# A change to a kernel

A Trainium2 kernel in Tile. Each change is traced through the code before it is run; then its result is given, and at the end why.

## The inputs

From the reference program:

~~~python
D_MODEL = 1024
BATCH = 1
SEQ = 256
DEPTH = 2
GRID_W = 64
CTX_LEN = 256
N_ATT_HEADS = 4
ATT_HEAD_DIM = 64
ATT_V_DIM = 2 * ATT_HEAD_DIM
QK_WIDTH = N_ATT_HEADS * 2 * ATT_HEAD_DIM
ATT_WIDTH = N_ATT_HEADS * ATT_V_DIM
CONV_WIDTH = D_MODEL // 4
CONV_WIDTH_K = 3
FOURIER_WIDTH = D_MODEL // 4
FOURIER_GROUPS = 4
FOURIER_GROUP_DIM = FOURIER_WIDTH // FOURIER_GROUPS
MIX_WIDTH = ATT_WIDTH + CONV_WIDTH + FOURIER_WIDTH
IN_WIDTH = 2 * QK_WIDTH + ATT_WIDTH + 3 * CONV_WIDTH + FOURIER_WIDTH
SPLITS = (QK_WIDTH, 2 * QK_WIDTH, 2 * QK_WIDTH + ATT_WIDTH,
          2 * QK_WIDTH + ATT_WIDTH + CONV_WIDTH,
          2 * QK_WIDTH + ATT_WIDTH + 2 * CONV_WIDTH,
          2 * QK_WIDTH + ATT_WIDTH + 3 * CONV_WIDTH)
D_FF = 4 * D_MODEL
Q_BLOCK = 128
ROPE_BASE = 10000.0
LN_EPS = 1e-5
RMS_EPS = 1e-5
DEEPNORM_ALPHA = (2 * DEPTH) ** 0.25
DEEPNORM_BETA = (8 * DEPTH) ** -0.25
N_A_LAYERS = DEPTH // 2
N_B_LAYERS = DEPTH - N_A_LAYERS
SSM_WIDTH = D_MODEL
def setup_inputs(seed=0):
    out = dict(first_inputs(seed))
    for name, value in second_inputs(seed + 1).items():
        if name != "x":
            out[name + "_2"] = value
    return out
def setup_inputs(seed=0):
    import zlib
    import numpy as np
    out = dict(_drawn_inputs(seed))
    spreads = {}
    factors = {'b_mod': 2.73,
     'diff_lambda': 3.012,
     'subln_w': 8.0,
     'conv_b': 8.0,
     'a_norm_g_2': 8.0,
     'a_mod_b_2': 8.0,
     'a_A_re_2': 8.0,
     'a_b_glu_2': 8.0,
     'kv_norm_g_2': 8.0,
     'kv_mod_b_2': 8.0,
     'k_norm_g_2': 8.0,
     'b_norm_g_2': 8.0,
     'b_mod_b_2': 7.208,
     'q_norm_g_2': 8.0}
    for name, (base, spread) in spreads.items():
        noise = np.random.default_rng([zlib.crc32(name.encode()), seed]).standard_normal(out[name].shape)
        drawn = base * np.exp(spread * noise) if base else spread * noise
        out[name] = jnp.asarray(drawn.astype(out[name].dtype))
    for name, factor in factors.items():
        out[name] = (out[name] * factor).astype(out[name].dtype)
    return out
~~~

## The kernel

This version passes the check below. Parts that the changes do not touch are left out, as marked.

~~~python
import math
from contextlib import ExitStack
import numpy as np
import concourse.bass as bass
import concourse.tile as tile
from concourse import mybir
from concourse._compat import with_exitstack
F32 = mybir.dt.float32
F32R = mybir.dt.float32r
I32 = mybir.dt.int32
AF = mybir.ActivationFunctionType
OP = mybir.AluOpType
AX = mybir.AxisListType
PSUM = bass.MemoryType.PSUM
DRAM = bass.MemoryType.DRAM
D = 1024
KT = D // 128
N = 256
ALPHA = 4.0 ** 0.25
RAW = 5
AHEAD = 3
# ... lines 22 to 28 stand in the diff
    p = np.arange(128)
    d = p % 64
    inv = (1.0 / (np.float32(10000.0) ** (np.arange(0, 32, 2, dtype=np.float32) / np.float32(32)))).astype(np.float32)
    tok = np.arange(256)
    pos = np.where((d < 32)[:, None], (tok // 64)[None], (tok % 64)[None]).astype(np.float32)
    ang = (pos * inv[d % 16][:, None]).astype(np.float32).astype(np.float64)
    sign = np.where(d % 32 < 16, -1.0, 1.0)[:, None]
    c = {"ident": np.eye(128)}
    c["cos"], c["sin"] = np.cos(ang), np.sin(ang) * sign
    j = np.arange(64)
    a = 2 * np.pi * (np.outer(j, j) % 64) / 64
# ... lines 40 to 42 left out
    a = 2 * np.pi * (np.outer(t, t) % 256) / 256
# ... lines 44 to 63 left out
_GROUPS = (("ident", "sel3", "selq"), ("cos", "sin", "cs64"), ("c256", "s256"), ("hd2", "selh", "tri", "mask"))
# ... lines 65 to 75 left out
def program(ctx: ExitStack, tc: tile.TileContext, A, out, taps=None):
    nc = tc.nc
    V, S, G, T, SP = nc.vector, nc.scalar, nc.gpsimd, nc.tensor, nc.sync
    MU, AD, SU = OP.mult, OP.add, OP.subtract
    const = ctx.enter_context(tc.tile_pool(name="const", bufs=1))
# ... lines 81 to 84 left out
    psum = ctx.enter_context(tc.tile_pool(name="psum", bufs=4, space=PSUM))
    ctx.enter_context(tc.manual_schedule())
    def at(shape, name="at"):
        return psum.tile(shape, F32, name=name, tag="ps", bufs=4)
# ... lines 89 to 92 left out
    def small(name, n, bufs=6, dt=F32):
        return tmp.tile([128, 64], dt, name=name, tag="small", bufs=14)[:, :n]
    def slot(name, dt=F32):
        return act.tile([128, 512], dt, name=name, tag="b")
# ... lines 97 to 105 left out
    def tap(name, tiles, n=None, dst=0):
        if taps is None or name not in taps:
# ... lines 108 to 113 left out
    def run(gen):
        for whole in gen:
            if whole is not False or state["fine"]:
                pump()
    def weave(main, *lanes):
        for _ in main:
            pump()
            for f in lanes:
                next(f, None)
        for f in lanes:
            run(f)
# ... lines 125 to 127 left out
        for _ in range(state["rate"]):
# ... lines 129 to 134 left out
    def chain(*gens):
        for g in gens:
            yield from g
# ... lines 138 to 159 left out
    state = dict(loaded=0, freed=0, split=0, rate=1, ahead=0, hi=(S,), fills=0, fine=False)
    def job(key, w2d, r0, cols, order=(0, 1, 2, 3), place=True, rows=False):
# ... lines 162 to 239 left out
    def parts2(t, ps):
        return [(t[:, a * 256:a * 256 + 256], ps[a]) for a in range(2)]
    w_mod = [A["w_mod"][l] for l in range(2)]
    vgroups, pgroups = [], []
    def build_plan():
        w = {nm: [A[nm][l] for l in range(2)] for nm in ("w_in", "w_out", "w_up", "w_down")}
        def fills(n):
            for _ in range(n):
                plan.extend(pgroups[state["fills"]][1])
                state["fills"] += 1
# ... lines 250 to 263 left out
        def mlp(l):
            us = []
            for g in range(4):
                for j in range(4):
                    nm = "up" if j < 2 else "down"
# ... lines 269 to 271 left out
            for i, u in enumerate(us):
# ... lines 273 to 275 left out
                while l == 0 and vg and 36 - len(vg) < (i - 2) * 1.2:
                    plan.append(vg.pop(0))
# ... lines 278 to 283 left out
        for i in range(8):
            mg.append([Unit(w_mod[0], 512 * h, 2048 + 512 * i) for h in range(2)])
# ... lines 286 to 288 left out
        for nm, m, n, bias, cols in mats:
            for i in range(n):
                c = cols if i < 4 else cols[:1]
                g = (vgroups if nm in ("l1", "a") else pgroups)
                g.append((nm, [Unit(m, 512 * h, 512 * i) for h in range(2)], i, bias, c))
# ... lines 294 to 298 left out
        for j in range(2):
            job(("u", j), A["a_w_in_2"][0], 0, j * 512, rows=(j == 0))
            if j == 0:
                fills(NFILL[2])
        for j in range(2):
            job(("z", j), A["a_w_in_2"][0], 0, 1024 + j * 512)
        fills(NFILL[3])
# ... lines 306 to 309 left out
        kv, wb = A["kv_w_2"], A["b_w_in_2"][0]
        for j in range(2):
            job(("fk", j), kv, 0, j * 512, rows=(j == 0))
            if j == 0:
# ... lines 314 to 319 stand in the diff
            job(("bout", j), A["b_w_out_2"][0], 0, j * 512, rows=(j == 0))
    mq, mg = {}, []
    build_plan()
    C = {}
# ... lines 324 to 332 left out
    ident = C["ident"]
# ... lines 334 to 341 left out
    def vec(b, name, ap, eng=G):
# ... lines 343 to 349 left out
    x0 = [[slot("x0") for _ in range(2)] for _ in range(4)]
# ... lines 351 to 357 left out
    for nm in ("a_A_re_2", "a_A_im_2"):
# ... lines 359 to 367 left out
        for nm in ("ln1_g", "ln1_b", "ln2_g", "ln2_b"):
# ... lines 369 to 372 left out
    for nm in ("a_norm_g_2", "a_mod_b_2", "a_b_glu_2", "kv_norm_g_2", "kv_mod_b_2", "b_norm_g_2", "b_mod_b_2"):
        vec(2, nm, rows(A[nm]))
    for nm in ("k_norm_g_2", "q_norm_g_2"):
        b, o = 1, fill[1]
        a = A[nm] if len(A[nm].shape) == 2 else A[nm].rearrange("(o p) -> o p", o=1)
        for h in range(2):
            G.dma_start(vrow[o:o + 1, b, 64 * h:64 * h + 64], a)
        VI[nm] = (b, o, 1)
        fill[b] += 1
    lam_in = slot("lam_in")
    G.dma_start(lam_in, A["diff_lambda"].rearrange("(o l) f d -> o (l f d)", o=1).to_broadcast([128, 512]))
# ... lines 384 to 387 left out
    def transposed(dst, src, rows_):
        w = src.free_size()
        p = at([128, 128], "pT")
        T.transpose(p[:w, :rows_], src, ident[:rows_, :rows_])
        V.tensor_copy(dst, p[:w, :rows_])
# ... lines 393 to 395 left out
    S.activation(ce, cT, AF.Exp, scale=-1.0)
    V.tensor_scalar(ce, ce, 1.0, None, op0=AD)
# ... lines 398 to 404 left out
    def VT(name):
        b, o, n = VI[name]
        return vT[:, b, o:o + n]
    trans_vec(0)
    ldr = t256("ldr", 128)[:32].rearrange("k (g p) -> k g p", g=2)
    V.tensor_copy(ldr, ld.rearrange("k (g o) -> k g o", o=1).to_broadcast([32, 2, 64]))
    trans_vec(3)
    dt = const.tile([128, 32], F32, name="dt")
    transposed(dt, ldr.rearrange("k g p -> k (g p)"), 32)
# ... lines 414 to 420 stand in the diff
        for h, u in enumerate(units):
            raw = raw_of(u)
            for q in range(4):
# ... lines 424 to 429 stand in the diff
        p8 = at([128, 4, 3], "g8")
        for i in range(4):
# ... lines 432 to 444 stand in the diff
            for s in range(2):
                V.tensor_tensor(mods["l0"][s][:, o:o + 4], p8[:, :, s], VT("b_mod0")[:, o:o + 4], op=AD)
        return gemv(mg[i], out_, True)
    def gemv_lanes(groups, lag=4):
# ... lines 449 to 455 left out
        def end(nm, i, bias, accs):
            p = at([128, 4, 2], "g8")
            for s, a in enumerate(accs):
                for q in range(4):
                    T.matmul(p[:, q, s:s + 1], a[:, q * 128:(q + 1) * 128], ones32[:, 0:1], start=True, stop=True)
            for s in range(len(accs)):
                V.tensor_tensor(mods[nm][s][:, 4 * i:4 * i + 4], p[:, :, s], VT(bias)[:, 4 * i:4 * i + 4], op=AD)
            known[nm] = known.get(nm, 0) + 1
        n = 0
        for nm, units, i, bias, cols in groups:
            accs = [slot("ga") for _ in cols]
            for h, u in enumerate(units):
                while u.raw is None or state["freed"] < plan.index(u) - LAG:
                    yield
                for j in range(4):
                    k = 4 * h + j
                    for a, c in zip(accs, cols):
# ... lines 473 to 479 left out
                    n += len(cols)
# ... lines 481 to 497 left out
        V.tensor_scalar(t, v.bitcast(I32), 1, None, op0=OP.logical_shift_right)
# ... lines 499 to 510 left out
        for _ in rsqrt_steps(dst, v, n):
            pass
    XP = [[const.tile([128, 512], F32, name=f"xT{s}{k}") for k in range(KT // 2)] for s in range(2)]
    XT = [[XP[s][k // 2][:, k % 2 * 256:k % 2 * 256 + 256] for k in range(KT)] for s in range(2)]
    COL = (slice(0, 256), slice(256, 512))
    class Stats:
        def __init__(self, s, sums=True):
# ... lines 518 to 545 left out
        def total_ln(self):
            self.p = self.total()
        def small_ln(self):
# ... lines 549 to 561 left out
        def spread_ln(self):
# ... lines 563 to 569 left out
        def small_rms(self):
# ... lines 571 to 575 left out
        def spread_rms(self):
# ... lines 577 to 580 left out
        for m, (hi, lo, src, sc, sh) in zip(ms, parts):
# ... lines 582 to 590 left out
    def mod_split2(hl, src, k, gp, sh):
        m, hi, lo = t512("m2"), hl[0].two(k), hl[1].two(k)
# ... lines 593 to 604 left out
    class Norm:
        def __init__(self, s, st, keep, mod=None, hl=None, cols=None):
# ... lines 607 to 614 left out
        def pair(self, k):
# ... lines 616 to 631 left out
        for _ in inter(*gens):
            pass
    def inter(*gens):
        gens = list(gens)
        while gens:
            for g in list(gens):
                if next(g, DONE) is DONE:
                    gens.remove(g)
                else:
                    yield
# ... lines 642 to 650 left out
        V.scalar_tensor_tensor(t[0], sc, 1.0, g, op0=AD, op1=MU)
        V.scalar_tensor_tensor(t[1], sc, 1.0, b, op0=AD, op1=MU)
        V.tensor_tensor(t[1], t[1], sh, op=AD)
        return t
    def wide_tiles(n=512):
        if n == 512:
            return [slot("mh", F32R) for _ in range(KT)], [slot("ml", F32R) for _ in range(KT)]
        return Tiles("mh", F32R), Tiles("ml", F32R)
    def transpose_x(j):
        for k in range(4 * j, 4 * j + 4):
            p = at([128, 4, 128], "pT")
            for i in range(4):
                T.transpose(p[:, i, :], x0[i][j][:, (k % 4) * 128:(k % 4) * 128 + 128], ident)
            for s in range(2):
                S.copy(XT[s][k].rearrange("p (a b) -> p a b", a=2), p[:, 2 * s:2 * s + 2, :])
    sc1p = pair8("sc1p")
    M0 = wide_tiles()
    def first_mod(q):
        def out_(p8):
            bias = VT("b_mod0")
            for s in range(2):
                m = mods["l0"][s]
                for j in range(2):
                    c = slice(8 * j + 2 * q, 8 * j + 2 * q + 2)
                    V.tensor_tensor(m[:, c], p8[:, 2 * j:2 * j + 2, s], bias[:, c], op=AD)
                V.tensor_scalar(sc1p[s][:, 2 * q:2 * q + 2], m[:, 8 + 2 * q:10 + 2 * q], 1.0, None, op0=AD)
        yield from gemv(mq[q], out_)
        for k in (2 * q, 2 * q + 1):
            mod_split([(M0[0][k][:, COL[s]], M0[1][k][:, COL[s]], XT[s][k], sc1p[s][:, k:k + 1], mods["l0"][s][:, k:k + 1])
                       for s in range(2)], start=True)
        yield
    def attention(l, heads, q, k, v, streams, sink):
        ntok = 2 * len(streams)
        units = [(h, s, i) for h in heads for s in range(len(streams)) for i in range(2)]
        st = {}
        def scores(u):
# ... lines 687 to 703 stand in the diff
            ex, sm = st[u]
            rc = small("rc", 2)
            V.reciprocal(rc, sm)
            V.tensor_tensor(rc[:, 1:2], rc[:, 1:2], nlam[l], op=MU)
            V.tensor_scalar(ex[1], ex[1], rc[:, 1:2], None, op0=MU)
            V.scalar_tensor_tensor(ex[0], ex[0], rc[:, 0:1], ex[1], op0=MU, op1=SU)
        def turn(u):
            e = st[u][0][0]
            kt = e.free_size() // 128
            pt = at([128, kt, 128], "pT")
            for j in range(kt):
                T.transpose(pt[:, j, :], e[:, j * 128:(j + 1) * 128], ident)
            aT = slot("aT").rearrange("p (a b) -> p a b", a=4)[:, :kt, :]
            S.copy(aT, pt)
            st[u] = aT
        def values(u):
            h, s, i = u
            t = 2 * s + i
            if t == 0:
                st[h] = (slot("o").rearrange("p (a b) -> p a b", a=4), small("ss", 4))
            o, ss = st[h]
            aT, t0 = st.pop(u), streams[s][1].start // 128
            kt = aT.shape[1]
            po = at([128, 128], "po")
            for j in range(kt):
                T.matmul(po, aT[:, j, :], v[t0 + j][:, h * 128:(h + 1) * 128], start=(j == 0), stop=(j == kt - 1))
            S.copy(o[:, t, :], po)
            sq = t256("sqo", 128)
            S.activation(sq, po, AF.Square, accum_out=ss[:, t:t + 1])
        def scale(h):
            o, ss = st[h]
            vv, r = small("ov", 4), small("or", 4)
# ... lines 736 to 767 left out
    def layer(l, mh, ml, first, ns):
# ... lines 769 to 812 left out
        hi, lo = {}, {}
# ... lines 814 to 871 left out
        ALL = slice(0, 512)
        streams = [(COL[0], ALL)] + ([(COL[1], COL[1])] if ns == 2 else [])
        att = lambda heads: attention(l, heads, q, k, v, streams, sink)
        uf = gemm(("uf", l), (mxh, mxl, n, ev_to("f", "u")))
        gg = gemm(("gg", l), (mxh, mxl, n, ev_to("gb", "gc")))
        first(l, ev_q, ev_k, ev_v, att, uf, gg, fourier, conv)
        tap(f"mixh{l}", [hi[i] for i in range(8)])
        tap(f"mixl{l}", [lo[i] for i in range(8)])
        def residual(stats, gate, j, tw_=tw):
            def ev(i, ps):
                m = 4 * j + i
                whole = n == 512 and len(tw_) == 2
                for a in range(2):
                    s, r = (tw_[a], m) if whole else (tw_[0], m + a)
                    V.scalar_tensor_tensor(XT[s][r], ps[:, 256 * a:256 * a + 256] if whole else ps[a],
                                           md[s][:, gate * 8 + r:gate * 8 + r + 1],
                                           XT[s][r], op0=MU, op1=AD)
                    if stats is not None and whole:
                        stats[s].add()
                if stats is not None and not whole:
# ... lines 892 to 895 left out
        H = [[hi[i] for i in range(8)], [lo[i] for i in range(8)]]
        stats = [Stats(s) for s in tw]
        run(gemm(("out", l, 0), (*H, n, residual(stats, 2, 0))))
        M2 = wide_tiles(n)
        g1, b1 = VT(f"ln1_g{l}"), VT(f"ln1_b{l}")
        keep = keep_of(g1, b1, ALPHA)
        norms = [Norm(s, stats[s], keep, mod_of(g1, b1, md[s][:, 32:40], md[s][:, 24:32]), M2) for s in tw]
        boundary(("out", l, 1), [(*cut(H, s), 256, residual(stats, 2, 1, (s,))) for s in tw], norms)
        tap(f"ln1_{l}", XT[0])
        tap(f"ln1_{l}", XT[1], dst=256)
# ... lines 906 to 912 stand in the diff
                def ev(i, ps):
                    m = 4 * j + i
                    r = t512("r")
                    for o, p in ((r, ps),) if c.stop - c.start == 512 else parts2(r, ps):
# ... lines 917 to 923 left out
                    else:
# ... lines 925 to 928 left out
                        for o in range(2):
                            a, b = (t[:, c] for t in hh[m + o])
                            S.copy(a, r[:, o * 256:o * 256 + 256])
# ... lines 932 to 937 left out
            for j in range(2):
                key = ("up", l, g, j)
                if g == 0 and j == 0:
                    start(key, [(*cut(M2, s), 256, ev_up(0, COL[s])) for s in tw], norms)
                else:
                    run(gemm(key, (*M2, n, ev_up(j, slice(0, n)))))
            H = [[hh[i][a] for i in range(8)] for a in range(2)]
            run(gemm(("down", l, g, 0), (*H, n, residual(stats if g == 3 else None, 5, 0))))
            if g < 3:
                run(gemm(("down", l, g, 1), (*H, n, residual(None, 5, 1))))
        if l == 0:
            while known.get("l1", 0) < 12:
                pump()
            m1, M3 = mods["l1"], [wide_tiles(N), wide_tiles(N)]
            mod = [mod_of(g2, b2, m1[s][:, 8:16], m1[s][:, 0:8]) for s in tw]
            keeps = [keep_of(g2, b2, ALPHA), None]
            norms = [Norm(s, stats[s], keeps[s], mod[s], M3[s], slice(0, 256)) for s in tw]
# ... lines 955 to 957 left out
        boundary(("down", l, 3, 1), [(*cut(H, s), 256, residual(stats, 5, 1, (s,))) for s in tw], norms)
        return norms, M3
    def boundary(key, passes, norms):
        g = gemm(key, *passes)
# ... lines 962 to 968 stand in the diff
        state["ahead"], state["hi"] = 0, (S,)
        conv = lambda i: split_weights(jobs[key].first + i + 4)
        next(g)
        a.st.total_ln()
        piece(g)
        all_of(a.st.small_ln())
        conv(1)
        next(g)
        a.st.spread_ln()
        piece(g)
        all_of(a.pair(0))
        conv(2)
        piece(g)
        all_of(a.pair(2))
        conv(3)
        piece(g)
        conv(4)
        for _ in g:
# ... lines 987 to 999 stand in the diff
        b.st.total_ln()
        piece(g)
        all_of(b.st.small_ln(), chain(a.pair(4), a.pair(6)))
        piece(g)
        next(g)
        b.st.spread_ln()
        piece(g)
        all_of(b.pair(0))
        piece(g)
        all_of(b.pair(2))
    def start(key, passes, norms):
        g = gemm(key, *passes)
        if len(passes) == 2:
            norm_along(norms, g)
            for k in (4, 6):
                piece(g)
                all_of(norms[1].pair(k))
        else:
            for k in (2, 4, 6, None):
                piece(g)
                if k:
                    all_of(norms[0].pair(k))
        for _ in g:
            pump()
    sM, sO, sT = ([scratch.tile([128, w], F32, name=f"{nm}{i}") for i in range(4)]
                  for nm, w in (("sM", 2048), ("sO", 2048), ("sT", 1536)))
# ... lines 1026 to 1045 left out
        V.scalar_tensor_tensor(o, a, s, b, op0=o1, op1=o2)
# ... lines 1047 to 1062 left out
        V.tensor_tensor(o, p, e.bitcast(F32), op=MU)
# ... lines 1064 to 1069 left out
        V.tensor_tensor(r2, r, r, op=MU)
        ts(p, r2, -1.9515295891e-4, MU, 8.3321608736e-3, AD)
        V.tensor_tensor(p, p, r2, op=MU)
# ... lines 1073 to 1075 left out
        V.tensor_tensor(p, p, r2, op=MU)
# ... lines 1077 to 1079 left out
        for _ in range(2):
# ... lines 1081 to 1083 left out
        V.tensor_tensor(a, s, s, op=MU)
# ... lines 1085 to 1092 left out
        V.tensor_tensor(x, a_re, dt, op=MU)
        exp_(mag, x)
        yield
        V.tensor_tensor(th, a_im, dt, op=MU)
# ... lines 1097 to 1100 left out
        V.tensor_tensor(br, mag, c1, op=MU)
        V.tensor_tensor(bi, mag, s1, op=MU)
        ts(nr, br, -1.0, AD)
        V.tensor_tensor(den, a_re, a_re, op=MU)
        V.tensor_tensor(x, a_im, a_im, op=MU)
        V.tensor_tensor(den, den, x, op=AD)
        V.reciprocal(den, den)
        yield
        V.tensor_tensor(cr, nr, a_re, op=MU)
        V.tensor_tensor(x, bi, a_im, op=MU)
        V.tensor_tensor(cr, cr, x, op=AD)
        V.tensor_tensor(cr, cr, den, op=MU)
        yield
        V.tensor_tensor(ci, bi, a_re, op=MU)
        V.tensor_tensor(x, nr, a_im, op=MU)
        V.tensor_tensor(ci, ci, x, op=SU)
        V.tensor_tensor(ci, ci, den, op=MU)
        r4 = t32(True)
        V.tensor_tensor(r4, mag, mag, op=MU)
        V.tensor_tensor(r4, r4, r4, op=MU)
# ... lines 1121 to 1129 left out
    def over(t, p0, np_, n, lead=None):
# ... lines 1131 to 1161 left out
        V.tensor_tensor(t1, src, over(s5v[re], p0, 4, 16, 2), op=MU)
        V.tensor_tensor(t2, src, over(s5v[im], p0, 4, 16, 2), op=MU)
        V.tensor_tensor(dst[:, 0], t1[:, 0], t2[:, 1], op=SU)
        V.tensor_tensor(dst[:, 1], t1[:, 1], t2[:, 0], op=AD)
    def s5_group(a):
        p0 = 4 * a
        cn = t256("cn").rearrange("p (j d n) -> p j d n", j=2, d=2)
        for j, nm in enumerate(("a_C_re_2", "a_C_im_2")):
# ... lines 1170 to 1173 left out
        for j, nm in enumerate(("a_B_re_2", "a_B_im_2")):
            v = A[nm].rearrange("b (k g) p c -> (b g) p k c", g=2)
            for g in range(2):
                S.dma_start(bn[64 * g:64 * g + 64, j], v[g][:, p0:p0 + 4, :])
        for _ in range(WAIT):
            yield
        CA = slot("CA").rearrange("p (n j k c) -> p n j k c", n=4, j=2, k=4)
        BA = slot("BA").rearrange("p (n j k c) -> p n j k c", n=4, j=2, k=4)
        B0 = t256("B0").rearrange("p (n j k c) -> p n j k c", n=2, j=2, k=4)
        pc = at([128, 2, 128], "pT")
        for j in range(2):
            T.transpose(pc[:, j, :], cn[:, j].rearrange("p d n -> p (d n)"), ident)
        for j in range(2):
            V.tensor_copy(B0[:, 1, j], bn[:, j])
            p5 = pc[:, j, :].rearrange("p (q g c) -> p q g c", q=4, g=2)
            for h in range(2):
                S.copy(CA[64 * h:64 * h + 64, 0, j], p5[64 * h:64 * h + 64, :, h, :])
        yield
        turn_by(B0[:, 0], B0[:, 1], "cr", "ci", p0)
        yield
        for n in range(4):
            turn_by(BA[:, n], BA[:, n - 1] if n else B0[:, 0], "br", "bi", p0)
            if n < 3:
                turn_by(CA[:, n + 1], CA[:, n], "br", "bi", p0)
            yield
        return CA, BA, B0
    def s5_prepare(a, i, mats):
        CA, BA, B0 = mats
        pp = slice(2 * i, 2 * i + 2)
        cz = [slot("cz") for _ in range(2)]
        G.memset(cz[1], 0.0)
        G.memset(cz[0], 0.0)
        yield
        bz = slot("bz")
# ... lines 1208 to 1217 stand in the diff
        for h in range(2):
            l = slice(64 * h, 64 * h + 64)
            for j in range(2):
                for k in range(2):
                    G.tensor_copy(d[l, k, j, :, h, :], BA[l, 3::-1, j, 2 * i + k, :])
# ... lines 1223 to 1227 left out
        s5["ready"].append((a, i, (cz, bz)))
        yield
    def s5_multiply(a, i, ops, tag):
        cz, bz = ops
        b, o = a // 2, 2 * (a % 2) + i
        p0 = 4 * a + 2 * i
        pi = psum.tile([128, 2, 128], F32, name="pi", tag=tag, bufs=4)
        for k in range(2):
            for j in range(2):
                c = k * 256
                T.matmul(pi[:, k, :], cz[j][:, c + 128:c + 256], cz[j][:, c:c + 128], start=(j == 0), stop=(j == 1))
        pm = psum.tile([128, 4, 128], F32, name="pm", tag=tag, bufs=4)
        for k in range(4):
            T.transpose(pm[:, k, :], bz[:, k * 128:(k + 1) * 128], ident)
        ii = t256("ii").rearrange("p (k n) -> p k n", k=2)
        G.memset(ii, 0.0)
        mz = slot("mz")
# ... lines 1245 to 1255 stand in the diff
            SP.dma_start(sM[b][:, o * 512:(o + 1) * 512], mz)
        s5["evac"].append(evac)
        s5["store"].append(store)
    units = [(a, i) for a in range(8) for i in range(2)]
    s5 = dict(left=len(units), cap=2, ready=[], evac=[], store=[])
    def s5_flow():
        for a, i in units:
            if i == 0:
                mats = yield from s5_group(a)
            yield from s5_prepare(a, i, mats)
            while len(s5["ready"]) >= s5["cap"]:
                yield
    def s5_mult(tag="ps"):
        s5_store()
        if s5["ready"]:
            s5_multiply(*s5["ready"].pop(0), tag)
            s5["left"] -= 1
    def s5_evac():
        while s5["evac"]:
            s5["evac"].pop(0)()
    def s5_store():
        while s5["store"] and not s5["evac"]:
            s5["store"].pop(0)()
    def s5_side(gap):
        while s5["left"]:
            if s5["ready"]:
                for _ in range(gap):
# ... lines 1283 to 1290 left out
    def lambdas():
        for l in range(2):
            dots = const.tile([128, 2], F32, name=f"dots{l}")
            for j in range(2):
                o = l * 256 + j * 128
                sc = small("lam_s", 64)
                V.scalar_tensor_tensor(sc, lam_in[:, o:o + 64], 1.0, lam_in[:, o + 64:o + 128], op0=MU, op1=MU,
                                       accum_out=dots[:, j:j + 1])
# ... lines 1299 to 1308 left out
    def first0(l, ev_q, ev_k, ev_v, att, uf, gg, fourier, conv):
# ... lines 1310 to 1329 left out
        constants(1, "cst1", G)
# ... lines 1331 to 1333 left out
        state["rate"] = 4
        run(gv)
# ... lines 1336 to 1339 left out
        run(qk[0])
        for s in range(2):
            for k in range(KT):
                G.tensor_scalar(XT[s][k], XT[s][k], ALPHA, 0.0, op0=MU, op1=AD)
        state["rate"] = 1
# ... lines 1345 to 1347 left out
        L = chain(qk[1], uf, inter(gg, fourier()))
        next(L)
        next(L)
        weave(att(range(4)), L, chain(*(gemv_l0(i) for i in range(6))), L)
        run(inter(conv(), chain(gemv_l0(6), gemv_l0(7))))
    def first1(l, ev_q, ev_k, ev_v, att, uf, gg, fourier, conv):
        both = [Two(M1[0][a], M1[1][a]) for a in range(2)]
# ... lines 1355 to 1357 left out
        for _ in gq:
            pass
        for i in range(8):
            piece(gk)
            if i < 2:
                all_of(norms[1].pair(4 + 2 * i))
        for _ in gk:
            pass
        run(gemm(("v", 1), (*both, 512, ev_v), tok=True))
# ... lines 1367 to 1373 stand in the diff
            self.a, self.b = a, b
        def __getitem__(self, k):
            return Half(self.a[k], self.b[k])
    class Half:
# ... lines 1378 to 1382 left out
    def mlp_side(l):
        if l:
            side.append(s5_turns())
        else:
            side.append(gemv_lanes(vgroups))
    norms, M1 = layer(0, *M0, first0, 2)
    tap("ln2_0", XT[0])
    norms, _ = layer(1, *M1[0], first1, 1)
    X = XT[0]
    st = Stats(0, sums=False)
    for k in range(0, KT, 2):
        if k:
            all_of(norms[0].pair(k))
        st.add(2)
    tap("ln2_1", X)
    constants(3, "cst1", G)
    def rms_pair(st, sets, keep=None):
        def pair(k):
            t = t512("nx") if keep is None else keep.two(k)
            V.tensor_tensor(in2(t), in2(XP[0][k // 2]), over2(st.R[:, 0, :]), op=MU)
# ... lines 1403 to 1405 left out
        return pair
    def gain_of(g, sc):
        t = pair8("gain")[0]
        V.scalar_tensor_tensor(t, sc, 1.0, g, op0=AD, op1=MU)
        return t
# ... lines 1411 to 1441 stand in the diff
            S.activation(o, p, AF.Tanh, scale=0.5)
        for o, p in parts2(t, ps):
            V.scalar_tensor_tensor(o, o, 1.0, p, op0=AD, op1=MU)
    def ev_z(j):
# ... lines 1446 to 1450 left out
        return t.rearrange("p (a b) -> p a b", b=64)
    def table(src, b, n):
        t = [slot("tab") for _ in range(n)]
        for i in range(n):
# ... lines 1455 to 1461 stand in the diff
        for i in range(8):
            c, w = slice(i * 64, (i + 1) * 64), mm_[i // 2][:, i % 2 * 256:]
            T.matmul(vr[:, c], w[:, :128], u[:, c], start=True, stop=True)
            T.matmul(vi[:, c], w[:, 128:256], u[:, c], start=True, stop=True)
        wr, wi, t1, t2 = (slot(nm) for nm in ("wr", "wi", "t1", "t2"))
        V.tensor_tensor(wr, vr, cos, op=MU)
        V.tensor_tensor(t1, vi, sin, op=MU)
        V.tensor_tensor(wr, wr, t1, op=AD)
        V.tensor_tensor(wi, vi, cos, op=MU)
        V.tensor_tensor(t2, vr, sin, op=MU)
        V.tensor_tensor(wi, wi, t2, op=SU)
        V.tensor_tensor_scan(t1, r4, wr, 0.0, op0=MU, op1=AD)
        yield
        V.tensor_tensor_scan(t2, r4, wi, 0.0, op0=MU, op1=AD)
        so, sj = table(sO, b, 4), table(sI, b, 2)
        sr, si, x1 = slot("sr"), slot("si"), slot("x1")
        G.memset(b3(sr)[:, :, 0:1], 0.0)
        G.memset(b3(si)[:, :, 0:1], 0.0)
        V.tensor_tensor(wr, t1, cos, op=MU)
        V.tensor_tensor(wi, t2, sin, op=MU)
        V.tensor_tensor(b3(sr)[:, :, 1:], b3(wr)[:, :, :63], b3(wi)[:, :, :63], op=SU)
        V.tensor_tensor(x1, t1, sin, op=MU)
        V.tensor_tensor(t2, t2, cos, op=MU)
        V.tensor_tensor(b3(si)[:, :, 1:], b3(x1)[:, :, :63], b3(t2)[:, :, :63], op=AD)
        yield
        py = at([128, 512], "py")
        for i in range(8):
            c, w = slice(i * 64, (i + 1) * 64), so[i // 2][:, i % 2 * 256:]
            T.matmul(py[:, c], sj[i // 4][:, i % 4 * 128:i % 4 * 128 + 128], u[:, c], start=True, stop=False)
            T.matmul(py[:, c], w[:, :128], sr[:, c], start=False, stop=False)
            T.matmul(py[:, c], w[:, 128:256], si[:, c], start=False, stop=True)
        y2 = t512("y2")
        S.activation(y2, py, AF.Square)
        V.tensor_scalar(y2, y2, 0.044715, 1.0, op0=MU, op1=AD)
        V.tensor_tensor(y2, y2, py, op=MU)
# ... lines 1497 to 1508 stand in the diff
    gz = [gemm(("z", j), (*AH, N, ev_z(j))) for j in range(2)]
    yh, yl = wide_tiles(N)
    for k in (2, 4, 6, None):
        piece(gu[0])
        if k:
            all_of(rn(k))
    for _ in gu[0]:
# ... lines 1516 to 1522 stand in the diff
    gh, gl = wide_tiles(N)
    def ev_glu(j):
        def ev(i, ps):
            k, t = 4 * j + i, t512("gl")
            for a in range(2):
                c = slice(a * N, a * N + N)
                S.activation(t[:, c], ps[a], AF.Tanh, bias=hb[:, k + a:k + a + 1], scale=0.5)
# ... lines 1530 to 1533 left out
    for j in range(2):
        run(gemm(("glu", j), (yh, yl, N, ev_glu(j))))
    def residual2(st, gate, j):
        def ev(i, ps):
            for a in range(2):
                k = 4 * j + i + a
                V.scalar_tensor_tensor(X[k], ps[a], gate[:, k:k + 1], X[k], op0=MU, op1=AD)
            if st is not None:
                st.add(2)
        return ev
    st = Stats(0, sums=False)
    mk, mb = mods["kv"][0], mods["b"][0]
    gk_, gq_ = gain_of(VT("kv_norm_g_2"), mk[:, 8:16]), gain_of(VT("b_norm_g_2"), mb[:, 8:16])
    gains = {}
    for nm, f in (("k_norm_g_2", 1.0), ("q_norm_g_2", 0.125)):
        gains[nm] = const.tile([128, 1], F32, name=f"gain_{nm}")
        V.tensor_scalar(gains[nm], VT(nm), f, None, op0=MU)
# ... lines 1551 to 1555 left out
    G.dma_start(wf, kv_w[:, 2048:2064].rearrange("(k p) n -> p k n", p=128))
    G.dma_start(fb, A["kv_f_bias_2"].rearrange("(o n) -> o n", o=1).to_broadcast([128, 16]))
    split(wfh, wfl, wf)
    for j in range(2):
        run(gemm(("aout", j), (gh, gl, N, residual2(st, md[:, 16:24], j))))
    tap("xa", X)
# ... lines 1562 to 1568 stand in the diff
        for k in range(0, KT, 2):
            mod_split2(QH, xn.two(k), k, gq_, mb)
            yield
    def forget():
        ls = tmp.tile([128, 2, 16], F32, name="ls", bufs=1)
        la = tmp.tile([128, 2, 16], F32, name="la", bufs=1)
        pf = at([128, 2, 16], "pf")
        for t in range(2):
            c = slice(t * 128, (t + 1) * 128)
# ... lines 1578 to 1583 left out
        V.tensor_tensor(la, la, ls, op=OP.min)
        S.activation(la, la, AF.Exp)
        S.activation(la, la, AF.Ln, bias=1.0)
        V.scalar_tensor_tensor(ls, ls, 0.0, la, op0=OP.min, op1=SU)
# ... lines 1588 to 1590 left out
        pc = at([128, 2, 16], "pc")
# ... lines 1592 to 1597 left out
        pF = at([16, 2, 128], "pT")
        for t in range(2):
            T.transpose(pF[:, t, :], Fc[:, t, :], ident)
# ... lines 1601 to 1604 left out
        Fd = scratch.tile([16, 2, N], F32, name="Fd")
# ... lines 1606 to 1615 left out
    def heads(key, hl, dst, gain):
        j = key[1]
        raws, sqs = [], []
        def ev(i, ps):
            r, s = slot("hr"), slot("hs")
            for (o, p), q in zip(parts2(r, ps), (s[:, :N], s[:, N:])):
                S.copy(o, p)
                S.activation(q, p, AF.Square)
            for a in range(2):
                raws.append(r[:, a * N:a * N + N])
                sqs.append(s[:, a * N:a * N + N])
        def post():
            pr = at([128, N], "pr")
            for i in range(4):
                T.matmul(pr[32 * i:32 * i + 32, :], C["hd2"], sqs[i], start=True, stop=True, tile_position=(0, 32 * i))
            va, r = t256("va"), t256("ro")
            V.tensor_scalar(va, pr, 1.0 / 64, 1e-6, op0=MU, op1=AD)
            rsqrt(r, va, N)
            yield
            for i in range(4):
                pb = at([128, N], "pR")
                T.matmul(pb, C["selh"][:, i * 128:(i + 1) * 128], r, start=True, stop=True)
                for h in range(2):
                    p = slice(64 * h, 64 * h + 64)
                    V.scalar_tensor_tensor(dst[4 * j + i][0:64, h * N:(h + 1) * N], raws[i][p], gain[p], pb[p],
                                           op0=MU, op1=MU)
                yield
        return gemm(key, (*hl, N, ev)), post()
    def ev_v(j):
        def ev(i, ps):
            vv[i, j] = slot("fv")
            S.copy(vv[i, j], ps)
        return ev
    oh, ol = wide_tiles(N)
    ot = [[slot("ot") for _ in range(2)] for _ in range(2)]
    def fox(hs):
        stt = {}
        def scores(h):
            k, a = h // 2, N * (h % 2)
            ps = at([128, 384], "sc")
            T.matmul(ps[:, :128], QA[k][0:66, a:a + 128], KA[k][0:66, a:a + 128], start=True, stop=True)
            T.matmul(ps[:, 128:], QA[k][0:66, a + 128:a + 256], KA[k][0:66, a:a + 256], start=True, stop=True)
# ... lines 1658 to 1665 stand in the diff
            stt[h] = (s, rs)
        def turn(h):
            s, rs = stt[h]
            pt = at([128, 3, 128], "pT")
            for j in range(3):
                T.transpose(pt[:, j, :], s[:, j * 128:(j + 1) * 128], ident)
            pT = slot("pT").rearrange("p (a b) -> p a b", a=4)[:, :3, :]
            S.copy(pT, pt)
            stt[h] = (pT, rs)
        def values(h):
            pT, rs = stt.pop(h)
            j, c = h // 8, (h % 8) * 64
            po = at([128, 2, 64], "po")
# ... lines 1679 to 1692 left out
    def gate(ks):
        for k in ks:
            p = at([128, 2, 128], "pT")
            j, c = k // 4, k % 4 * 128
            for i in range(2):
                T.transpose(p[:, i, :], ot[i][j][:, c:c + 128], ident)
            t = t256("og")
            V.scalar_tensor_tensor(t, p.rearrange("p a b -> p (a b)"), 0.5, zT[k // 2][:, k % 2 * N:k % 2 * N + N],
                                   op0=MU, op1=MU)
            split(oh[k], ol[k], t)
            yield
# ... lines 1704 to 1706 left out
    for k in (2, 4, 6, None):
        piece(gk)
        if k:
            all_of(rn(k))
    for _ in gk:
        pass
    next(qm)
    next(qm)
    weave(gq, chain(qm, pk), forget())
    gv = gemm(("fv", 0), (*KH, N, ev_v(0)), tok=True, nm=2)
    weave(gv, pq)
    gk, pk = heads(("fk", 1), KH, KA, gains["k_norm_g_2"])
    gq, pq = heads(("fq", 1), QH, QA, gains["q_norm_g_2"])
    gv = gemm(("fv", 1), (*KH, N, ev_v(1)), tok=True, nm=2)
    zT = {}
# ... lines 1722 to 1728 stand in the diff
        run(gemm(("bout", j), (oh, ol, N, residual2(None, mb[:, 16:24], j))))
    for k in range(KT):
        p = at([128, 2, 128], "pT")
        for i in range(2):
            T.transpose(p[:, i, :], X[k][:, i * 128:(i + 1) * 128], ident)
# ... lines 1734 to 1736 left out
_INS = ["x", "c", "ctx", "c_ctx", "w_mod", "b_mod", "w_in", "diff_lambda", "subln_w", "conv_w", "conv_b", "w_out",
        "ln1_g", "ln1_b", "w_up", "w_down", "ln2_g", "ln2_b", "c_2", "a_norm_g_2", "a_mod_w_2", "a_mod_b_2",
        "a_w_in_2", "a_log_dt_2", "a_A_re_2", "a_A_im_2", "a_B_re_2", "a_B_im_2", "a_C_re_2", "a_C_im_2", "a_D_2",
        "a_w_glu_2", "a_b_glu_2", "a_w_out_2", "kv_norm_g_2", "kv_mod_w_2", "kv_mod_b_2", "kv_w_2", "kv_f_bias_2",
        "k_norm_g_2", "b_norm_g_2", "b_mod_w_2", "b_mod_b_2", "b_w_in_2", "q_norm_g_2", "b_w_out_2"]
def kernel(**inputs):
    import concourse.bacc as bacc
    from concourse.bass_utils import run_bass_kernel_spmd
# ... lines 1745 to 1754 left out
~~~

## The check

Each version is built for the chip and then run in the instruction-level simulator with its race detector on. The run must end, and the outputs must be finite and agree with the reference within bounds. A version can fail by a data race, a semaphore race, a deadlock, NaN or inf, wrong values, a read of memory that it has not written, or a refusal by the build. The simulator fills memory that was never written with NaN and refuses most reads of bytes that still belong to an earlier tile. Tile gives a tile its slot at its first write; tiles of one tag take their slots in the order in which the code first writes them, while other ready work may be reordered; a deadlock over slots is found when the kernel is built.

## Change 1, to the kernel above

~~~diff
--- before.py
+++ after.py
@@ -22,7 +22,7 @@
 LAG = 2
 WAIT = 4
 NSLOT = 42
-NFILL = (3, 1, 2, 2, 2)
+NFILL = (3, 1, 3, 1, 1)
 NEG = -1.0e30
 SWAP = [(i + 16) % 32 for i in range(32)]
 def _constants():
@@ -314,6 +314,7 @@
                 fills(NFILL[4])
             job(("fq", j), wb, 0, j * 512)
             job(("fv", j), kv, 0, 1024 + j * 512, rows=True)
+        fills(len(pgroups) - state["fills"])
         for j in range(2):
             job(("fz", j), wb, 0, 1024 + j * 512)
         for j in range(2):
@@ -414,7 +415,7 @@
     mods = {}
     for nm, n, s in (("l0", 48, 2), ("l1", 48, 2), ("a", 24, 1), ("kv", 16, 1), ("b", 24, 1)):
         mods[nm] = [const.tile([128, n], F32, name=f"mod_{nm}{i}") for i in range(s)]
-    def gemv(units, out_, wait=False):
+    def gemv(units, out_, wait=False, halves=False):
         while wait and any(u.raw is None for u in units):
             yield
         ps = at([128, 512], "gv")
@@ -424,6 +425,8 @@
                 T.matmul(ps[32 * q:32 * q + 32, :], cs1[:, 4 * h + q, :], raw[:, q, :], start=(h == 0), stop=(h == 1),
                          tile_position=(0, 32 * q))
             done_with(u)
+            if halves and h == 0:
+                yield
         g = t512("gsb")
         S.copy(g, ps)
         yield
@@ -432,13 +435,16 @@
             T.matmul(p8[:, i, :], g[:, i * 128:(i + 1) * 128], C["sel3"], start=True, stop=True)
         out_(p8)
         yield
-    def filler():
-        if pgroups:
-            nm, units, i, bias, cols = pgroups.pop(0)
-            o = 4 * i
+    def fillers():
+        for nm, units, i, bias, cols in pgroups:
             def out_(p8):
-                V.tensor_tensor(mods[nm][0][:, o:o + 4], p8[:, :, 2], VT(bias)[:, o:o + 4], op=AD)
-            yield from gemv(units, out_)
+                V.tensor_tensor(mods[nm][0][:, 4 * i:4 * i + 4], p8[:, :, 2], VT(bias)[:, 4 * i:4 * i + 4], op=AD)
+            yield from gemv(units, out_, halves=True)
+    rest = fillers()
+    def fill_in(n):
+        for _ in range(n):
+            next(rest, None)
+            yield
     def gemv_l0(i):
         def out_(p8):
             o = 16 + 4 * i
@@ -687,17 +693,18 @@
             h, s, i = u
             qc, kc = streams[s]
             nk = kc.stop - kc.start
-            mx, sm, ex = small("mx", 2), small("sm", 2), []
-            ps = []
+            sm, ex, mx, ps = small("sm", 2), [], [], []
             for p in range(2):
                 r = slice(64 * p, 64 * p + 64)
                 c = slice(qc.start + i * 128, qc.start + i * 128 + 128)
                 ps.append(at([128, nk], "sc"))
                 T.matmul(ps[p], q[h][r, c], k[h][r, kc], start=True, stop=True)
             for p in range(2):
-                V.tensor_reduce(mx[:, p:p + 1], ps[p], axis=AX.X, op=OP.max, negate=True)
+                mx.append(small("mx", 1))
+                V.tensor_reduce(mx[p], ps[p], axis=AX.X, op=OP.max, negate=True)
+            for p in range(2):
                 e = slot("e")[:, :nk]
-                S.activation(e, ps[p], AF.Exp, bias=mx[:, p:p + 1], scale=1.0, accum_out=sm[:, p:p + 1])
+                S.activation(e, ps[p], AF.Exp, bias=mx[p], scale=1.0, accum_out=sm[:, p:p + 1])
                 ex.append(e)
             st[u] = (ex, sm)
         def combine(u):
@@ -906,7 +913,7 @@
         stats = [Stats(s) for s in tw]
         g2, b2 = VT(f"ln2_g{l}"), VT(f"ln2_b{l}")
         mlp_side(l)
-        state["hi"] = (S, G)
+        state["hi"] = (S,) if l else (S, G)
         for g in range(4):
             hh = {}
             def ev_up(j, c):
@@ -962,7 +969,7 @@
         a = norms[0]
         if len(passes) == 1:
             run(g)
-            idle(a.st.total_ln, a.st.small_ln, a.st.spread_ln, a.pair, NFILL[1] if key[0] == "out" else 1)
+            idle(a.st.total_ln, a.st.small_ln, a.st.spread_ln, a.pair, (1, 1, 1))
             return
         for _ in range(4):
             piece(g)
@@ -987,13 +994,13 @@
             pass
         state["ahead"] = AHEAD
     def idle(total, small_, spread, pair, n):
-        f = chain(*(filler() for _ in range(n)))
-        next(f, None)
+        run(fill_in(n[0]))
         total()
         all_of(small_())
-        run(f)
+        run(fill_in(n[1]))
         spread()
         all_of(pair(0))
+        run(fill_in(n[2]))
     def norm_along(norms, g):
         a, b = norms
         next(g)
@@ -1208,10 +1215,15 @@
         d0, d1 = (t.rearrange("p (k n g c) -> p k n g c", k=2, g=2, c=16) for t in cz)
         for h in range(2):
             l = slice(64 * h, 64 * h + 64)
-            S.mul(d1[l, :, 0:4, h, :], CA[l, :, 1, pp, :].rearrange("p n k c -> p k n c"), -1.0)
-            G.tensor_copy(d0[l, :, 0:4, h, :], CA[l, :, 0, pp, :].rearrange("p n k c -> p k n c"))
             for j, d in enumerate((d0, d1)):
-                S.copy(d[l, :, 4:8, h, :], B0[l, 0, j, pp, :].rearrange("p k (o c) -> p k o c", o=1).to_broadcast([64, 2, 4, 16]))
+                s = CA[l, :, j, pp, :].rearrange("p n k c -> p k n c")
+                o = B0[l, 0, j, pp, :].rearrange("p k (o c) -> p k o c", o=1).to_broadcast([64, 2, 4, 16])
+                if j:
+                    S.mul(d[l, :, 0:4, h, :], s, -1.0)
+                    S.copy(d[l, :, 4:8, h, :], o)
+                else:
+                    G.tensor_copy(d[l, :, 0:4, h, :], s)
+                    G.tensor_copy(d[l, :, 4:8, h, :], o)
         G.memset(bz, 0.0)
         yield
         d = bz.rearrange("p (k r t g c) -> p k r t g c", k=2, r=2, t=4, g=2)
@@ -1245,11 +1257,9 @@
         def evac():
             for t in range(4):
                 r = slice(32 * t, 32 * t + 32)
-                for k in range(2):
-                    V.scalar_tensor_tensor(ii[r, k, 32 * t:32 * t + 32], ident[r, r], VT("a_D_2")[r, p0 + k:p0 + k + 1],
-                                           pi[r, k, :32], op0=MU, op1=AD)
-                if t < 3:
-                    S.copy(ii[r, :, 32 * t + 32:], pi[r, :, 32:128 - 32 * t])
+                S.copy(ii[r, :, 32 * t:], pi[r, :, :128 - 32 * t])
+            for k in range(2):
+                V.scalar_tensor_tensor(ii[:, k, :], ident, VT("a_D_2")[:, p0 + k:p0 + k + 1], ii[:, k, :], op0=MU, op1=AD)
             S.copy(mz, pm.rearrange("p a b -> p (a b)"))
         def store():
             SP.dma_start(sI[b][:, o * 256:(o + 1) * 256], ii.rearrange("p k n -> p (k n)"))
@@ -1367,7 +1377,7 @@
         side.extend((flow, s5_side(2)))
         state["fine"] = True
         L = chain(uf, inter(gg, fourier()))
-        weave(att(range(4)), L, chain(*(filler() for _ in range(NFILL[0]))), L)
+        weave(att(range(4)), L, fill_in(9), L)
         run(conv())
     class Two:
         def __init__(self, a, b):
@@ -1411,31 +1421,16 @@
     md = mods["a"][0]
     AH = wide_tiles(N)
     rn = rms_pair(st, [(gain_of(VT("a_norm_g_2"), md[:, 8:16]), md[:, 0:8], AH)])
-    idle(st.total_ln, st.small_rms, st.spread_rms, rn, 1)
+    idle(st.total_ln, st.small_rms, st.spread_rms, rn, (2, 1, 1))
     while side:
         pump()
-    movers = (V, S, G)
-    turn_ = [0]
-    def move(dst, src, scale=None, engines=movers):
-        e = engines[turn_[0] % len(engines)]
-        turn_[0] += 1
-        if scale is not None:
-            (S.mul(dst, src, scale) if e is S else e.tensor_scalar(dst, src, scale, None, op0=MU))
-        else:
-            (S.copy if e is S else e.tensor_copy)(dst, src)
     U = {}
     zT, yT = {}, {}
     def ev_u(j):
         def ev(i, ps):
-            b = 2 * j + i // 2
-            U[b], t_ = slot("U"), slot("u")
-            u4 = U[b].rearrange("p (a q j) -> p a q j", a=2, q=4)
-            for o, p in parts2(t_, ps):
+            t = U[2 * j + i // 2] = slot("u")
+            for o, p in parts2(t, ps):
                 S.copy(o, p)
-            for a in range(2):
-                for q in range(4):
-                    for t in range(4):
-                        move(u4[32 * t:32 * t + 32, a, q, :], t_[32 * q:32 * q + 32, a * N + t:a * N + N:4])
         return ev
     def silu2(t, ps):
         for o, p in parts2(t, ps):
@@ -1455,7 +1450,15 @@
             SP.dma_start(t[i], src[b][:, i * 512:(i + 1) * 512])
         return t
     def ssm(b):
-        u = U[b]
+        pu = at([128, 512], "pu")
+        p4, u4 = (t.rearrange(f, a=2, q=4) for t, f in ((pu, "p (a q j) -> p a q j"), (U[b], "p (a j q) -> p a q j")))
+        for q in range(4):
+            for t in range(4):
+                r, s = slice(32 * q, 32 * q + 32), slice(32 * t, 32 * t + 32)
+                T.matmul(p4[s, :, q, :], ident[:, r], u4[:, :, t, :], start=True, stop=True,
+                         tile_position=(0, 32 * t))
+        u = slot("U")
+        S.copy(u, pu)
         mm_, (cos, sin, r4) = table(sM, b, 4), table(sT, b, 3)
         yield
         vr, vi = at([128, 512], "vr"), at([128, 512], "vi")
@@ -1497,12 +1500,16 @@
         S.activation(y2, y2, AF.Tanh, scale=math.sqrt(2 / math.pi))
         V.scalar_tensor_tensor(y2, y2, 1.0, py, op0=AD, op1=MU)
         yield
-        y4 = y2.rearrange("p (a q j) -> p a q j", a=2, q=4)
+        py = at([128, 512], "pu")
+        p4, y4 = (t.rearrange("p (a q j) -> p a q j", a=2, q=4) for t in (py, y2))
+        for q in range(4):
+            for t in range(4):
+                r, s = slice(32 * q, 32 * q + 32), slice(32 * t, 32 * t + 32)
+                T.matmul(p4[r, :, t, :], ident[:, s], y4[:, :, q, :], start=True, stop=True,
+                         tile_position=(0, 32 * q))
         y = yT[b] = slot("y")
         for a in range(2):
-            for q in range(4):
-                for t in range(4):
-                    move(y[32 * q:32 * q + 32, a * N + t:a * N + N:4], y4[32 * t:32 * t + 32, a, q, :], 0.5)
+            S.mul(y[:, a * N:a * N + N].rearrange("p (j t) -> p t j", t=4), p4[:, a], 0.5)
         split(yh.two(2 * b), yl.two(2 * b), y)
         yield
     gu = [gemm(("u", j), (*AH, N, ev_u(j))) for j in range(2)]
@@ -1516,7 +1523,7 @@
         pass
     L = chain(gu[1], gz[0])
     weave(inter(ssm(0), ssm(1)), L, L)
-    weave(inter(ssm(2), ssm(3)), gz[1], chain(*(filler() for _ in range(NFILL[3]))))
+    weave(inter(ssm(2), ssm(3)), gz[1], fill_in(5))
     tap("sg", [yT[i] for i in range(4)])
     hb = const.tile([128, KT], F32, name="half_b")
     V.tensor_scalar(hb, VT("a_b_glu_2"), 0.5, None, op0=MU)
@@ -1562,7 +1569,7 @@
     KH, QH = wide_tiles(N), wide_tiles(N)
     xn = Tiles("xn")
     rn = rms_pair(st, [(gk_, mk[:, 0:8], KH)], xn)
-    idle(st.total_ln, st.small_rms, st.spread_rms, rn, NFILL[4])
+    idle(st.total_ln, st.small_rms, st.spread_rms, rn, (1, 1, 1))
     KA, QA = ([slot(nm) for _ in range(KT)] for nm in ("KA", "QA"))
     vv = {}
     def q_mod():
@@ -1658,8 +1665,10 @@
             s = slot("s")[:, :384]
             V.tensor_tensor(s, ps, C["mask"], op=AD)
             mx, sm = small("mx", 2), small("sm", 2)
-            for i, c in ((0, slice(0, 128)), (1, slice(128, 384))):
+            cs = slice(0, 128), slice(128, 384)
+            for i, c in enumerate(cs):
                 V.tensor_reduce(mx[:, i:i + 1], s[:, c], axis=AX.X, op=OP.max, negate=True)
+            for i, c in enumerate(cs):
                 S.activation(s[:, c], s[:, c], AF.Exp, bias=mx[:, i:i + 1], accum_out=sm[:, i:i + 1])
             rs = small("rs", 2)
             V.reciprocal(rs, sm)
@@ -1722,7 +1731,7 @@
     gz = [gemm(("fz", j), (*QH, N, ev_z(j))) for j in range(2)]
     L = chain(gk, inter(gq, pk), inter(gv, pq))
     weave(fox(range(8)), L, L)
-    L = chain(gz[0], inter(gz[1], gate(range(4))))
+    L = chain(gz[0], inter(gz[1], gate(range(4)), fill_in(9)))
     weave(fox(range(8, 16)), L, L)
     run(gate(range(4, 8)))
     for j in range(2):
~~~

### Trace

1. Hunks in order.
 - `NFILL` becomes (3, 1, 3, 1, 1). A new `fills(len(pgroups) - state["fills"])` stands before the `fz` jobs. Both concern plan order and raw weight buffers.
 - `gemv` gains `halves`, a yield between its two units with the PSUM tile `gv` open.
 - `filler()` is replaced by one generator `rest` and `fill_in(n)`.
 - `scores`: `mx` becomes two tiles of tag `small`, and both reductions precede both exponentials.
 - `state["hi"]` is `(S,)` for l = 1.
 - `idle` takes three step counts; its callers follow.
 - `s5_prepare`: the d0 copies move to G.
 - `evac`: four S copies, then two V ops over all of `ii`.
 - `ev_u` and `ssm`: partition moves become matmuls with `ident` into `pu`, tag `ps`.
 - `fox`: reductions before exponentials.

2. Do the fill groups still come out whole and in time? A group now takes three steps: first unit and yield; second unit, `S.copy(g, ps)` and yield; `p8`, `out_` and yield. `mats` sends only "l1" and "a" to `vgroups`. From the `mods` widths, `pgroups` holds kv with 16/4 = 4 groups and b with 24/4 = 6, so 10 groups and 30 steps.
 The consumers are: 9 in `first1` (groups 1 to 3), 3 at the l = 1 "out" boundary (4), 3 at "down" (5), 2+1+1 in the idle of "a" (6 and the first half of 7), 5 beside `ssm(2)` (rest of 7, then 8), 3 in the kv idle (9), and up to 9 at the gate (10; then `next(rest, None)` returns nothing).
 The total is 9+3+3+4+5+3 = 27, and the last lane supplies 3. All ten complete.

3. Are the mods written before they are read? `gain_of(VT("b_norm_g_2"), mb[:, 8:16])` and the kv gain follow the weave with `fill_in(5)`, when groups 1 to 8 are done. With kv first, these are all of kv and b columns 0 to 15. The old counts, 3+1+1+1+2 = 8, gave the same coverage there. `mb[:, 16:24]` is read by the last `residual2`; groups 9 and 10 are finished by the weave with `gate(range(4))`, which precedes it. The lane runs to its end through `for f in lanes: run(f)`. Closed.

4. Late binding: `out_` now reads `nm`, `i`, `bias` of the loop in `fillers`. `gemv` calls `out_(p8)` before its last yield, and the loop advances only on a later `next`. The names still belong to that group.

5. Does the plan supply those units? Sums: 3+1+3+1+1 = 9, and the added call gives 10-9 = 1. Groups 5, 6, 7 stand after `("u", 0)`, group 8 after the z jobs, group 9 after fk 0, group 10 before fz. Two cases run against plan order. The second unit of group 7 precedes u 1 and z but is used beside `ssm(2)`; both units of group 10 precede fz 0 but are used after `gz[0]`. They pin one and two raw buffers out of `RAW = 5`, leaving four and three. Tile allocates from a free pool, so later loads can use the others. The loader's own lines are left out; nothing printed demands freeing in plan order for these units.

6. `gv` now stays open over a trip: can PSUM slots, four of tag `ps`, lock up? In `first1` an open `gv`, with `pi` and `pm` waiting for `evac`, would be three, and `scores` wants two. The second score matmul would need a slot. Order in `scores`: reduce 0 writes `mx[0]`, reduce 1 writes `mx[1]`, then exp 0 first writes `sm`. Tag order puts `sm` after `mx[1]`, so the first score tile cannot release before the second score matmul runs. Relief must come from elsewhere.
 The S copies out of `pi` need only `pi` and `ii`, and `G.memset(ii, 0.0)` has already written `ii`, so they need no new slot. Likewise the second half of `gv` needs no new PSUM slot. These are ready by their data, but `tc.manual_schedule()` keeps each engine's written order, so they cannot be moved ahead of work written before them. Whether `evac` really falls after a `scores` call is in omitted lines. No cycle is shown by the printed lines; this remains the weakest place.

7. The same question after the idle of "a": `gv` of group 7 is open and `st.R` is held while `while side: pump()` runs. If s5 work remained, `pi` and `pm` would fill the four. `pc` would then wait for `evac`, whose copies from `pi` help only if they are written first, since `tc.manual_schedule()` keeps each engine's order. In `ssm` itself `pu` is read by `S.copy(u, pu)` before the yield, `vr`/`vi` end with `wi`, and the second `pu` ends with the `S.mul`; at most two are needed at a time with three free. No hold crosses a yield there.

8. `mx` as two tiles: three `small` tiles per unit instead of two, of 14. Each `mx` ends at its exponential. Bias `mx[p]` is [128, 1], written by reduce p. `accum_out` still fills `sm[:, p]`, read by `combine`.

9. `s5_prepare`: for j = 0, `d0[l, :, 0:4, h, :]` gets `CA[..., 0, ...]` and `4:8` gets `B0[l, 0, 0]` broadcast. For j = 1, d1 gets minus CA and plain B0. These are the old values. Every new G operand is SBUF; the shapes are [64, 2, 4, 16]. Both zero memsets precede through Tile's tracking.

10. `evac`: t = 0 copies `pi[0:32, :, :128]` to columns 0 to 127; t = 1 copies 96 columns to 32 onward; t = 3 copies 32 to 96 onward. Old diagonal block plus old upper part equals this range. The rest is the memset zero. Then `ident * D + ii` adds D on the diagonal and zero elsewhere, with the same column `p0 + k`. Both V inputs are now SBUF and start at partition 0, so the quadrant hazard of the Trainium skill's VectorE page does not arise. S reads PSUM, which is legal.

11. Input turn, by numbers: old `U[32t+m, a, q, j] = t_[32q+m, 256a+4j+t]`. New `u4` from `"p (a j q)"` gives `u4[p, a, t, j]` at 256a+4j+t. The matmul with `ident[:, 32q:32q+32]` picks rows 32q+m and writes `p4[32t+m, a, q, j]`. For q = 0, t = 0; q = 1, t = 2; q = 3, t = 3 the two agree. K is 128 and M is 32, with output start 32t and tile position (0, 32t), as the TensorE page requires. Output is 128 columns within one bank.

12. Does `start=True` on 16 writes to one bank spoil anything? The PSUM page of the Trainium skill says it clears bits over bank and quadrant, not data, and no group accumulates here. Every column of every quadrant is written by (t, q), so `S.copy(u, pu)` reads only written bytes. All sixteen use row tile 0 with full K, so no two row tiles meet.

13. Output turn: old `y[32q+m, 256a+t+4j] = 0.5*y4[32t+m, a, q, j]`. New `p4[32q+m, a, t, j]` takes `y4[32t+m, a, q, j]`, and `"p (j t) -> p t j"` with the 0.5 lands at 4j+t. Equal. The name `py` is rebound after its last read, and the old tile's readers are recorded.

14. `U[2j+i//2]` is filled whole by `parts2`; b = 0, 1 come from `gu[0]`, run first, and b = 2, 3 from `gu[1]` inside `L`, drained before `ssm(2)`. In `fox` the reductions write separate columns of `mx`, each before its exponential. `hi` only chooses an engine.

15. Weighing: the arithmetic, coverage and operand rules close. The residual danger is a build-time slot deadlock around the open `gv`. The riskiest new access is the read of `pu`, closed by the 16 matmuls covering all (t, q). A pass is forecast.

Verdict before the run: it passes the check (chance of passing: 72 in 100).

### Result

The version passed the check.

## Why change 1 passed

A near version failed with a data race:

~~~text
PsumBankConflict: PSUM bank conflict (core 0): PE WRITE(pu_11609) and the earlier PE WRITE(pu_11609) both use PSUM bank 3, partitions 0-31, and nothing orders them: the earlier instruction is PE instruction #5963 and engine PE is only synchronized with PE instructions through #5950. PSUM collision: two Tensor Engine matmuls from different row tiles (stationary operands at SBUF partitions 0 and 32, tiling mode 32x32) write the same PSUM bank quadrant (partitions 0-31 and 0-31) without ordering. The PE array runs different row tiles of one tiling mode concurrently; on trn2 this is NRT error 1004 (PSUM_COLLISION) at 4 or more fp32 columns per matmul and silently wrong sums at 1-2 columns.
[cut]
~~~

From that version to this one:

~~~diff
--- before.py
+++ after.py
@@ -1456,6 +1456,6 @@
             for t in range(4):
                 r, s = slice(32 * q, 32 * q + 32), slice(32 * t, 32 * t + 32)
-                T.matmul(p4[s, :, q, :], ident[r, r], u4[r, :, t, :], start=True, stop=True,
-                         tile_position=(32 * q, 32 * t))
+                T.matmul(p4[s, :, q, :], ident[:, r], u4[:, :, t, :], start=True, stop=True,
+                         tile_position=(0, 32 * t))
         u = slot("U")
         S.copy(u, pu)
@@ -1506,6 +1506,6 @@
             for t in range(4):
                 r, s = slice(32 * q, 32 * q + 32), slice(32 * t, 32 * t + 32)
-                T.matmul(p4[r, :, t, :], ident[s, s], y4[s, :, q, :], start=True, stop=True,
-                         tile_position=(32 * t, 32 * q))
+                T.matmul(p4[r, :, t, :], ident[:, s], y4[:, :, q, :], start=True, stop=True,
+                         tile_position=(0, 32 * q))
         y = yT[b] = slot("y")
         for a in range(2):
~~~

The riskiest spot is the two partition turns in `ssm`, which replace the engine copies by 16 matmuls each into one `pu` bank. In the first turn every q writes the quadrant `p4[s, :, q, :]` of a given t. In the second, every t writes the quadrant `p4[r, :, t, :]` of a given q.

The rule comes from the PSUM page of the Trainium skill and from the message: two TensorE writes from different row tiles of one tiling mode into one bank and quadrant collide unless ordered. Program order on TensorE does not count as that order.

The near version used `ident[r, r], u4[r, :, t, :]` with `tile_position=(32 * q, 32 * t)`, and `ident[s, s], y4[s, :, q, :]` with `(32 * t, 32 * q)`. Its run reported two writes of `pu` in bank 3, partitions 0-31, from stationary operands at partitions 0 and 32, the earlier one being PE instruction #5963 while engine PE was synchronized only through #5950. Both turns name their tile `pu`, so which turn it was is not printed; each had the fault.

Here `ident[:, r], u4[:, :, t, :]` with `(0, 32 * t)`, and `ident[:, s], y4[:, :, q, :]` with `(0, 32 * q)`, contract all 128 partitions. Every matmul then has row tile 0, only the column tile varies, and the identity columns still select the same 32 rows.

On a chip. No chip run of this version is shown, and a pass in the simulator leaves that open.

The trace in hindsight. Step 12 decided it: "All sixteen use row tile 0 with full K, so no two row tiles meet"; step 13 gives the second turn's indices but does not repeat that test, which holds there too.

Step 1 is false in "the d0 copies move to G": the `0:4` copy was already on G, and only the `4:8` copy moved. Step 8 is false in "three `small` tiles per unit instead of two": `rc` in `combine` makes it four instead of three. Step 5 is false in "Two cases run against plan order": groups 5, 6 and the first unit of 7 stand after `("u", 0)` in the plan but are used before `gu[0]` runs, and group 9 stands after `("fk", 0)` but is used in the `idle` before that product.

Steps 5, 6 and 7 rested on left-out lines (the loader, where `evac` runs, what `st.R` holds), as did the use of `hi` in step 14. The pass settles that the build found no slot deadlock and that the fill groups arrive in time.

To carry over. When partition moves become small matmuls with a tile position, check that all matmuls of one tiling mode writing one PSUM bank and quadrant share a row tile or are ordered by a wait or an explicit drain; contracting over all 128 partitions with selected identity columns keeps them in row tile 0.
